# A change to a kernel

A Trainium2 kernel in raw Bass. Each change is traced through the code before it is run; then its result is given, and at the end why.

## The inputs

From the reference program:

~~~python
D_MODEL = 1024
BATCH = 1
SEQ = 512
DEPTH = 1
DN_HEADS = 8
DN_HEAD_DIM = 128
DN_DIM = DN_HEADS * DN_HEAD_DIM
DN_CHUNK = 64
CONV_WIDTH = 4
SGU_GROUPS = 8
SGU_GROUP_DIM = 128
SGU_DIM = SGU_GROUPS * SGU_GROUP_DIM
SGU_CHUNK = 128
N_GROUPS = 4
EXPERTS_PER_GROUP = 4
N_EXPERTS = N_GROUPS * EXPERTS_PER_GROUP
TOP_K_IN_GROUP = 2
EXPERT_FF = 256
DEEPNORM_ALPHA = (2.0 * DEPTH) ** 0.25
DEEPNORM_BETA = (8.0 * DEPTH) ** -0.25
LN_EPS = 1e-5
NORM_EPS = 1e-6
PROJ_SIZES = (3 * DN_DIM, DN_DIM, DN_HEADS, DN_HEADS, 2 * SGU_DIM, D_MODEL, D_MODEL)
PROJ_DIM = sum(PROJ_SIZES)
DEPTH_2 = 2
N_MIXERS = 2
BLOCK_Q = 128
EPS = 1e-6
FOX_HEADS = 16
FOX_HEAD_DIM = D_MODEL // FOX_HEADS
FOX_IN = 3 * D_MODEL + FOX_HEADS
FORGET_BIAS_INIT = 3.0
MLA_HEADS = 16
MLA_Q_RANK = 384
MLA_KV_RANK = 256
MLA_NOPE_DIM = 64
MLA_ROPE_DIM = 32
MLA_V_DIM = 64
MLA_QK_DIM = MLA_NOPE_DIM + MLA_ROPE_DIM
MLA_IN = MLA_Q_RANK + MLA_KV_RANK + MLA_ROPE_DIM
ROPE_THETA = 10000.0
D_EXPERT = 256
def setup_inputs(seed=0):
    out = dict(first_inputs(seed))
    for name, value in second_inputs(seed + 1).items():
        if name != "x":
            out[name + "_2"] = value
    return out
def setup_inputs(seed=0):
    import zlib
    import numpy as np
    out = dict(_drawn_inputs(seed))
    spreads = {}
    factors = {'sgu_ln_g': 3.916,
     'sgu_ln_b': 8.0,
     'router_group_b': 8.0,
     'router_expert_b': 8.0,
     'b_ada_2': 3.686,
     'mix_norm_2': 8.0,
     'ffn_norm_2': 3.396,
     'fox_q_norm_2': 8.0,
     'fox_k_norm_2': 8.0,
     'mla_q_lat_norm_2': 8.0,
     'mla_kv_lat_norm_2': 8.0,
     'mla_q_norm_2': 8.0,
     'mla_k_norm_2': 8.0,
     'moe_b_grp_2': 7.414,
     'moe_b_rt_2': 8.0}
    for name, (base, spread) in spreads.items():
        noise = np.random.default_rng([zlib.crc32(name.encode()), seed]).standard_normal(out[name].shape)
        drawn = base * np.exp(spread * noise) if base else spread * noise
        out[name] = __import__('jax').numpy.asarray(drawn.astype(out[name].dtype))
    for name, factor in factors.items():
        out[name] = (out[name] * factor).astype(out[name].dtype)
    return out
~~~

## The kernel

This version passes the check below. Parts that the changes do not touch are left out, as marked.

~~~python
from collections import namedtuple
from contextlib import ExitStack
import concourse.bass as bass
from concourse import mybir
ALU = mybir.AluOpType
ACT = mybir.ActivationFunctionType
F32 = mybir.dt.float32
I32 = mybir.dt.int32
X_AXIS = mybir.AxisListType.X
P = 128
BANK = 512
N_BANKS = 8
# ... lines 13 to 16 left out
        self.sem, self.made, self.at, self.due = sem, 0, 0, 0
    def begin(self, names, rounds=1):
        assert self.at == self.due, "a stage's steps have all been made"
        self.names, self.rounds, self.base, self.at = list(names), rounds, self.made, 0
# ... lines 21 to 25 left out
    def done(self, ins, name):
        assert self.names[self.at % len(self.names)] == name, (name, self.names[self.at % len(self.names)])
        self.at += 1
        ins.then_inc(self.sem, 1)
    def wait(self, eng, name, i=0):
        eng.wait_ge(self.sem, self.value(name, i))
# ... lines 32 to 38 left out
        self.turn = 1
# ... lines 40 to 62 left out
    def issue(self, sp, most=None):
# ... lines 64 to 74 left out
def build(nc, D, OUT, stop=None):
    S, DM = D["x"].shape[1], D["x"].shape[2]
    T = S // P
    KD = DM // P
    H = D["a_log"].shape[1]
# ... lines 80 to 92 left out
    with ctx:
# ... lines 94 to 97 left out
        bank = [ctx.enter_context(nc.psum_tensor(f"bank{i}", [P, BANK], F32)) for i in range(N_BANKS)]
        ident = sb("ident", [P, P])
        tri = sb("tri", [P, P])
        strict = sb("strict", [P, P])
        ones = sb("ones", [P, P])
# ... lines 103 to 106 left out
        work = sb("work", [P, 7 * 4096])
# ... lines 108 to 113 left out
        def bcast(ap, *shape):
            return ap.to_broadcast(list(shape))
        N_MAIN, N_EXTRA = NE, (2 * S - NE) // P
# ... lines 117 to 120 left out
        PE, AC, DV, PO = (Steps(sem(n)) for n in ("pe_steps", "act_steps", "dve_steps", "pool_steps"))
        loaded = sem("loaded")
        loads = [0]
        W = Weights(ring, [sem(f"slot{i}_landed") for i in range(RING)])
        def load(eng, dst, src):
            eng.dma_start(dst, src).then_inc(loaded, 16)
            loads[0] += 16
# ... lines 128 to 164 left out
        def stage(pe=(), act=(), dve=(), pool=(), rounds=1):
            for s, names in ((PE, pe), (AC, act), (DV, dve), (PO, pool)):
                s.begin(names, rounds)
# ... lines 168 to 170 left out
            pe_n = [("turned", t, h) for t in tiles for h in range(2)]
# ... lines 172 to 177 left out
                def _(pe):
                    for t in tiles:
                        if ready:
                            ready[0].wait(pe, ready[1] + (t,))
                        for h in range(2):
                            b = bank[2 * t + h]
                            for j in range(min(4, blocks - 4 * h)):
                                k = 4 * h + j
                                last = nc.tensor.transpose(b[:, j * P:(j + 1) * P], src[:, t, k * P:(k + 1) * P], ident[:, :])
                            PE.done(last, ("turned", t, h))
# ... lines 188 to 194 left out
                def _(act):
                    if prep:
                        prep("act", act)
                    keep(act, AC, lambda o, i: nc.scalar.activation(o, i, ACT.Copy), 0)
                @block.vector
                def _(dve):
                    if prep:
                        prep("dve", dve)
                    keep(dve, DV, lambda o, i: nc.vector.tensor_copy(o, i), 1)
                @block.gpsimd
                def _(pool):
                    if prep:
                        prep("pool", pool)
                @block.sync
                def _(sp):
                    if dma:
                        dma(sp)
                    W.issue(sp)
# ... lines 213 to 302 left out
                def _(act):
                    if by == "act":
                        take_away(act)
                @block.vector
                def _(dve):
                    if by == "dve":
                        take_away(dve)
                    for i in beside if by == "act" else ():
                        sum_slab(dve, i, beside)
                @block.sync
                def _(sp):
                    move_slabs(sp, beside, spread(slabs, len(widths)))
                    W.issue(sp)
# ... lines 316 to 338 left out
        stage(dve=links("zero", 1), pool=links("const", 6 + 3 * NL))
        with nc.Block() as block:
            @block.sync
            def _(sp):
                load(sp, resid[:, :, :], x_tok)
                load(sp, c_rows, D["c_2"][0].rearrange("(k p) -> k p", p=P))
                load(sp, conv_rows[NCR:NCR + SG, :], D["spatial_b"][0])
                load(sp, conv_rows[0:NCR, :], D["conv_w"][0].rearrange("w (b p) -> (w b) p", p=P))
                wait_loads(sp)
                W.issue(sp)
            @block.vector
            def _(dve):
                chain(DV, dve, "zero")(nc.vector.memset(buf[6][:, 3 * DM:4 * DM], 0.0))
# ... lines 352 to 374 left out
            def _(pe):
                n = conv_rows.shape[0]
                PE.done(nc.tensor.transpose(bank[2][:, 0:n], conv_rows, ident[0:n, 0:n]), "conv")
                PE.done(nc.tensor.transpose(bank[3][:, 0:KD], c_rows, ident[0:KD, 0:KD]), "c")
            @block.scalar
            def _(act):
                PE.wait(act, "conv")
                AC.done(nc.scalar.activation(small[:, 16:16 + conv_rows.shape[0]], bank[2][:, 0:conv_rows.shape[0]], ACT.Copy), "conv")
                PE.wait(act, "c")
                AC.done(nc.scalar.activation(c_cols, bank[3][:, 0:KD], ACT.Silu), "c")
# ... lines 385 to 391 left out
        stage([x for b in range(NB + 1) for x in ([("block", b)] if b < NB else []) + ([("turned", b - 1)] if b else [])],
              [(s, b) for b in range(NB) for s in ("silu", "kept")], dve_names)
# ... lines 394 to 417 left out
                        W.mark_used(chunk, PE.sem, PE.value(("block", b)))
# ... lines 419 to 435 left out
            def _(act):
                for b in range(NB):
                    DV.wait(act, ("tap3", b))
                    if b >= 2:
                        PE.wait(act, ("turned", b - 2))
                    AC.done(nc.scalar.activation(conv_out[b % 2], conv_acc[b % 2], ACT.Silu), ("silu", b))
                    PE.wait(act, ("turned", b))
                    dst = (q_tok, k_tok, vd_tok)[b // 8][:, :, (b % 8) * P:(b % 8 + 1) * P]
                    AC.done(nc.scalar.activation(dst, bank[4 + b % 4][:, :].rearrange("p (t n) -> p t n", t=T), ACT.Copy), ("kept", b))
            @block.gpsimd
            def _(pool):
                fills = [y_rows[i * P:(i + 1) * P, :] for i in range(N_MAIN, N_MAIN + N_EXTRA)]
                for i, rows_ in enumerate(fills):
                    PE.wait(pool, ("block", i * NB // len(fills)))
                    pool.dma_start(rows_, buf[6][:, 3 * DM:4 * DM]).then_inc(zero_filled, 16)
            @block.sync
            def _(sp):
                load(sp, ab_w, rows(w_in)[:, :, 4 * DN:UV_OFF])
                load(sp, small[:, 256:256 + H], D["a_log"].partition_broadcast(P))
                load(sp, small[:, 264:264 + H], D["dt_bias"].partition_broadcast(P))
                load(sp, sp_nat, D["spatial_w"][0].rearrange("g t s -> t g s"))
                load(sp, sgu_g, D["sgu_ln_g"].partition_broadcast(P))
                load(sp, sgu_b, D["sgu_ln_b"].partition_broadcast(P))
                wait_loads(sp)
                W.issue(sp)
# ... lines 461 to 508 left out
                    DV.done(nc.vector.tensor_scalar_add(ssq[i], ssq[i], EPS), ("eps", i))
# ... lines 510 to 514 left out
                DV.done(nc.vector.tensor_scalar(tmp_a, a_in, -1.0, None, ALU.mult), "neg")
# ... lines 516 to 530 left out
                            DV.done(nc.vector.scalar_tensor_tensor(out=v, in0=v, scalar=float(P) ** -0.5, in1=r, op0=ALU.mult, op1=ALU.mult), ("unit", i, t))
                        else:
                            DV.done(nc.vector.tensor_tensor(v, v, r, ALU.mult), ("unit", i, t))
# ... lines 534 to 555 left out
            def _(sp):
                move_slabs(sp, beside, [NA - 1] + spread(24, 3))
                W.issue(sp)
# ... lines 559 to 632 left out
                DV.done(nc.vector.tensor_scalar_add(vrstd, vmv[:, :, 1], LN_EPS), "eps")
# ... lines 634 to 638 left out
                    DV.done(nc.vector.scalar_tensor_tensor(out=x, in0=x, scalar=vrstd[:, t:t + 1], in1=sgu_b, op0=ALU.mult, op1=ALU.add), ("bias", t))
# ... lines 640 to 651 left out
                        DV.done(nc.vector.tensor_copy(gatedT[:, t - 1, 4:8, :], bank[1][:, :].rearrange("p (j n) -> p j n", j=4)), ("kept", t - 1))
# ... lines 653 to 669 left out
            def _(sp):
                move_slabs(sp, beside, spread(12, 2))
                W.issue(sp)
# ... lines 673 to 679 left out
        qk, negT, inv_t, inv = (heads(buf[5][:, i * DM:(i + 1) * DM]) for i in range(4))
# ... lines 681 to 687 left out
        HU = 2
        units = range(H // HU)
        pe_n = (["sums", "qT", "kT", "kbT"] + [("kk", u) for u in units] + [("qk", h) for h in halves] + [("t0", u) for u in units] +
                [(s, l, h) for l in LV for s in ("lev", "dinv") + (("turn",) if l < NL - 1 else ()) for h in units] +
                [(s, h) for s in ("ks", "qs") for h in halves] + [("vn", h) for h in halves] + [(s, h) for s in ("o", "s") for h in halves])
        ac_n = (["g", "e", "rest", "decay", ("qT", 0), ("qT", 1), ("kbT", 0), ("kbT", 1)] + [("t0", u) for u in units] +
                [(s, l, h) for l in LV for s in ("lev",) + (("turn",) if l < NL - 1 else ()) for h in units] + [("vn", h) for h in halves])
        dv_n = (["rest", "beg", ("diff", 0), ("diff", 1), "clip", "eye", ("kT", 0), ("kT", 1)] + [(s, u) for u in units for s in ("neg", "first")] +
                [("qk", h) for h in halves] + [("add", l, h) for l in LV for h in units] +
                [(s, h) for h in halves for s in ("rk", "r")] + [(s, h) for h in halves for s in ("oq", "o", "sg", "s")])
        po_n = ["kb", "vb", "kd", "causal"]
        stage(pe_n, ac_n, dv_n, po_n, rounds=T)
# ... lines 700 to 704 left out
        with nc.Block() as block:
# ... lines 706 to 871 left out
            def _(pool):
                nc.gpsimd.memset(state[:, :], 0.0).then_inc(state_zeroed, 1)
                for c in range(T):
# ... lines 875 to 885 left out
                    PO.done(nc.gpsimd.affine_select(out=qk, in_=qk, compare_op=ALU.is_ge, fill=0.0, base=0,
                                                    pattern=[[0, H], [1, P]], channel_multiplier=-1), "causal")
            @block.sync
            def _(sp):
                load(sp, sc[:, 128:256], D["dn_norm_g"].partition_broadcast(P))
                wait_loads(sp)
                W.issue(sp)
        def rms_stage(items, eps, scratch, then=None, at=0):
# ... lines 894 to 915 left out
                def _(act):
                    for j, (i, t) in enumerate(jobs):
                        if j >= 2:
                            DV.wait(act, ("ssq", j - 2))
                        AC.done(nc.scalar.activation(sq[j], items[i][0](t), ACT.Square), ("square", j))
                    for i, a in enumerate(all_of):
                        DV.wait(act, ("eps", i))
                        AC.done(nc.scalar.activation(a, a, ACT.Ln), ("log", i))
                    for i, a in enumerate(all_of):
                        AC.wait(act, ("log", i))
                        AC.done(nc.scalar.activation(a, a, ACT.Exp, scale=-0.5), ("inv", i))
# ... lines 927 to 933 left out
                        DV.done(nc.vector.tensor_scalar(a, a, 1.0 / items[i][2], eps, ALU.mult, ALU.add), ("eps", i))
# ... lines 935 to 939 left out
                            DV.done(nc.vector.tensor_tensor(x(t), x(t), bcast(st[j].unsqueeze(2), P, n, w), ALU.mult), ("unit", j))
# ... lines 941 to 951 left out
                def _(pool):
                    for j, (i, t) in enumerate(jobs):
                        x, n, w, gain, after = items[i]
                        DV.wait(pool, ("unit", j))
                        PO.done(nc.gpsimd.tensor_tensor(x(t), x(t), bcast(gain.unsqueeze(1), P, n, w), ALU.mult), ("gain", j))
                @block.sync
                def _(sp):
                    if then:
                        then(sp)
                        wait_loads(sp)
                    W.issue(sp)
# ... lines 963 to 1013 left out
        def moe(outT, gain, shift, gate_w, up_w, down_w, group_w, group_b, expert_w, expert_b, x_tok, late=None, mod=None):
# ... lines 1015 to 1044 left out
            ac_n = norm_acts(0) + [x for t in tiles for x in (norm_acts(t + 1) if t + 1 < T else []) + [("kept", t, 0), ("kept", t, 1)]] + ["gexp", "dif"]
            if gain is not None:
                dv_n = [x for t in tiles for x in [("drained", t), ("half0", t)]]
                dv_n += [x for t in tiles for x in [("drained", T + t), ("half1", t), ("mean", t), ("scaled", t), ("x", t)]]
            else:
                dv_n = [x for t in tiles for x in [("mid", t), ("drained", t)]]
# ... lines 1051 to 1062 left out
            root = small[:, 184:184 + T]
# ... lines 1064 to 1066 left out
            with nc.Block() as block:
                @block.sync
                def _(sp):
                    load(sp, rw[:, :, 0:NG], rows(group_w))
                    load(sp, rw[:, :, NG:nrt], rows(expert_w))
                    load(sp, rb[:, 0:NG], group_b.partition_broadcast(P))
                    load(sp, rb[:, NG:nrt], expert_b.partition_broadcast(P))
                router_loads = loads[0]
                @block.tensor
                def _(pe):
# ... lines 1077 to 1088 left out
                    def turn(t):
# ... lines 1090 to 1156 left out
                def _(dve):
# ... lines 1158 to 1191 left out
                            DV.done(V.scalar_tensor_tensor(out=x_tok[:, t, :], in0=resid[:, t, :], scalar=r_, in1=sc2, op0=ALU.mult, op1=ALU.mult), ("scaled", t))
# ... lines 1193 to 1195 left out
                    dve.wait_ge(loaded, router_loads)
                    PO.wait(dve, ("const", N_CONST - 1))
# ... lines 1198 to 1266 left out
                def _(pool):
                    link = chain(PO, pool, "const")
                    G = nc.gpsimd
# ... lines 1270 to 1285 left out
                def _(sp):
                    for t in tiles:
                        if t in (0, 3):
                            W.issue(sp, 2)
                        DV.wait(sp, ("x", t))
                        sp.dma_start(x_rows[t * P:(t + 1) * P, :], x_tok[:, t, :]).then_inc(x_stored, 16)
# ... lines 1292 to 1375 left out
                def _(sp):
                    W.issue(sp)
                    assert W.issued == ids[4]
                    W.issued += 2 * NE - 4
                    if mod is not None:
                        DV.wait(sp, ("weight", N_WEIGHT - 1))
                        modulation_loads(sp, mod)
                    if late:
                        late(sp)
# ... lines 1385 to 1435 left out
                def _(dve):
# ... lines 1437 to 1446 left out
                    def body(e, par, pair, first=False, early=False, last=False):
# ... lines 1448 to 1455 left out
                        if mod is not None and BIAS_AT <= e < BIAS_AT + 4:
                            i = e - BIAS_AT
                            part = ada_sum[32 * i:32 * i + 1, i * B_ADA:(i + 1) * B_ADA]
                            dve.wait_ge(loaded, mod_loads)
                            DV.done(nc.vector.tensor_tensor(part, part, b_ada[32 * i:32 * i + 1, :], ALU.add), ("bias", i))
# ... lines 1461 to 1484 left out
            with nc.Block() as block:
# ... lines 1486 to 1518 left out
                def _(act):
                    def body(x):
                        e = act.value_load(ctl[0:1, bass.ds(x, 1)], min_val=0, max_val=NE - 1)
                        row = bass.ds(x * P + N_MAIN * P, P)
# ... lines 1523 to 1535 left out
                        act.dma_start(y_rows[row, :], yg[0]).then_inc(E_out, 16)
# ... lines 1537 to 1566 left out
        ROW_OF = [(sc2, 4, 0), (sc2, 4, 1), (sh2, 3, 0), (sh2, 3, 1), (g2row, 5, 0), (g2row, 5, 1), (g1row, 2, 0), (g1row, 2, 1)]
# ... lines 1568 to 1570 left out
        class Combine:
# ... lines 1572 to 1602 left out
            def sums(self, pe):
                def row(i):
# ... lines 1605 to 1608 left out
                pe.wait_ge(loaded, self.rows.mod_loads)
# ... lines 1610 to 1619 left out
            def turn(self, pe, t, banks):
                pe.wait_ge(AC.sem, AC.value(("normed", t)))
                if t:
                    pe.wait_ge(AC.sem, AC.value(("kept", t - 1, 3)))
                    pe.wait_ge(DV.sem, DV.value(("kept", t - 1, 7)))
# ... lines 1625 to 1629 left out
            def keep_rows(self, act):
                for t in range(T) if self.ln else ():
                    AC.done(nc.scalar.activation(resid[:, t, :], resid[:, t, :], ACT.Copy, scale=ALPHA), ("alpha", t))
                for i in range(2, len(ROW_OF)):
                    act.wait_ge(PE.sem, PE.value(("row", i)))
# ... lines 1635 to 1641 left out
            def norm(self, act, t):
                r = self.root[:, t:t + 1]
                act.wait_ge(DV.sem, DV.value(("bias", t) if self.ln else ("add", t, 1)))
# ... lines 1645 to 1649 left out
                act.wait_ge(AC.sem, AC.value(("root", t)))
                AC.done(nc.scalar.activation(y_in[2 * t], resid[:, t, :], ACT.Copy, scale=r), ("normed", t))
            def keep_act(self, act, t, b):
                act.wait_ge(PE.sem, PE.value(("turned", t, 0)))
                act.wait_ge(DV.sem, DV.value("sc1"))
                for k in range(4):
                    AC.done(nc.scalar.activation(featT[:, k, t * P:(t + 1) * P], b[:, k * P:(k + 1) * P], ACT.Identity,
                                                 scale=sc_cols[:, k:k + 1], bias=sh_cols[:, k:k + 1]), ("kept", t, k))
            def keep_dve(self, dve, t, b):
                dve.wait_ge(PE.sem, PE.value(("turned", t, 1)))
# ... lines 1660 to 1663 left out
            def scales(self, dve):
                for h in range(2):
                    dve.wait_ge(PE.sem, PE.value(("row", h)))
# ... lines 1667 to 1678 left out
                        dve.wait_ge(DV.sem, DV.value(("add", t, 0)))
                    dve.wait_ge(gathered[2 * t + i], 16 * (self.rows.nth + 1))
                    DV.done(nc.vector.scalar_tensor_tensor(out=x, in0=y_in[2 * t + i], scalar=w[:, t:t + 1], in1=x, op0=ALU.mult, op1=ALU.add), ("add", t, i))
                if self.ln:
                    dve.wait_ge(DV.sem, DV.value(("add", t, 1)))
# ... lines 1684 to 1692 left out
                DV.done(nc.vector.scalar_tensor_tensor(out=x, in0=x, scalar=r, in1=ln2_b, op0=ALU.mult, op1=ALU.add), ("bias", t))
        rows_a = moe(yT, buf[4][:, 0:DM], buf[4][:, DM:2 * DM], D["expert_w_gate"][0], D["expert_w_up"][0], D["expert_w_down"][0],
                     D["router_group_w"][0], D["router_group_b"], D["router_expert_w"][0], D["router_expert_b"], resid, late=ln2_loads, mod=0)
        NHB = D["fox_b_f_2"].shape[1]
        T4 = lambda a, n: a.rearrange("p (t n) -> p t n", t=T)
        h_tok2 = T4(work[:, 0:T * DM], DM)
        def attention(dk, q_at, k_at, v_at, qT_at, q_root, k_gain, cumT=None):
            wq = NHB * dk
            q, k = (T4(work[:, a:a + T * wq], wq) for a in (q_at, k_at))
            v = T4(work[:, v_at:v_at + T * DM], DM)
            G = NHB // 2
            dkp = max(dk, 96)
            DVH = DM // NHB
# ... lines 1706 to 1717 stand in the diff
                        for h in hd:
                            for i, x in enumerate((q, k)):
                                if h >= 4:
                                    (AC, DV)[i].wait(pe, ("kept", i, h - 4))
                                c = (grp * G + h) * dk
                                for t in range(T):
                                    last = nc.tensor.transpose(bank[2 * (h % 4) + i][0:dk, t * P:(t + 1) * P], x[:, t, c:c + dk], ident[:, :])
                                PE.done(last, ("turn", i, h))
                    @block.scalar
                    def _(act):
                        for h in hd:
                            PE.wait(act, ("turn", 0, h))
                            AC.done(nc.scalar.activation(turned[0][0:dk, h, :], bank[2 * (h % 4)][0:dk, :], ACT.Copy), ("kept", 0, h))
                    @block.vector
                    def _(dve):
                        for h in hd:
                            PE.wait(dve, ("turn", 1, h))
                            DV.done(nc.vector.tensor_scalar(turned[1][0:dk, h, :], bank[2 * (h % 4) + 1][0:dk, :], k_gain[0:dk, :], None, ALU.mult),
# ... lines 1736 to 1857 stand in the diff
        def experts_b(l, outT):
            return moe(outT, None, None, D["moe_w_gate_2"][l], D["moe_w_up_2"][l], D["moe_w_down_2"][l], D["moe_w_grp_2"][l], D["moe_b_grp_2"][l:l + 1, :],
                D["moe_w_rt_2"][l], D["moe_b_rt_2"][l:l + 1, :], h_tok2, mod=l + 1 if l == 0 else None)
# ... lines 1861 to 1867 stand in the diff
        NR = T * NHB
        roots = [small[:, 0:NR], small[:, 192:192 + NR]]
        gains = small[0:FD, 256:258]
        k_gain = small[:, 258:259]
        squares = [work[:, 4 * 4096 + i * BANK:4 * 4096 + (i + 1) * BANK] for i in range(4)]
        HPC = BANK // FD
# ... lines 1874 to 1879 left out
        F_AT, CUM_AT, TURN_AT, Q_AT, K_AT = 8, 12, 16, 9, 17
# ... lines 1881 to 1885 left out
        pe_n = cb_a.sum_names() + cb_a.turn_names(0) + [("sum", 0, 0)] + cb_a.turn_names(1) + [("sum", 1, 0), ("sum", 0, 1)] + cb_a.turn_names(2)
        pe_n += [("sum", 1, 1), ("sum", 0, 2)] + cb_a.turn_names(3) + [("sum",) + jobs[j] for j in range(5, 8)]
        ac_n = cb_a.row_names() + cb_a.ln_root_names(0) + cb_a.norm_names(0) + cb_a.ln_root_names(1) + cb_a.keep_names(0, 0) + cb_a.norm_names(1)
        ac_n += job_acts(0) + cb_a.ln_root_names(2) + cb_a.keep_names(1, 0) + cb_a.norm_names(2) + job_acts(1) + cb_a.ln_root_names(3) + job_acts(2)
        ac_n += cb_a.keep_names(2, 0) + cb_a.norm_names(3) + job_acts(3) + job_acts(4) + cb_a.keep_names(3, 0) + job_acts(5) + job_acts(6) + job_acts(7)
        dv_n = cb_a.first_names() + cb_a.add_names(0) + cb_a.ln_names(0) + cb_a.add_names(1) + cb_a.keep_names(0, 1) + cb_a.ln_names(1) + cb_a.add_names(2)
        dv_n += cb_a.keep_names(1, 1) + cb_a.ln_names(2) + cb_a.add_names(3) + cb_a.ln_names(3) + cb_a.keep_names(2, 1) + cb_a.keep_names(3, 1) + ["k_gain"]
        for j, job in enumerate(jobs):
            if j >= 8:
                pe_n += ["f"] if j == F_AT else ["cum"] if j == CUM_AT else ["cumT"] if j == TURN_AT else []
                pe_n += [("sum",) + job]
                ac_n += job_acts(j)
            ac_n += ["exp", "log"] if j == F_AT else ["cum"] if j == CUM_AT else ["cumT"] if j == TURN_AT else []
# ... lines 1899 to 1908 stand in the diff
                W.issue(sp, 2)
                load(sp, gains[:, 0:1], D["fox_q_norm_2"].rearrange("o p -> p o"))
                load(sp, gains[:, 1:2], D["fox_k_norm_2"].rearrange("o p -> p o"))
                PE.wait(sp, ("row", len(ROW_OF) - 1))
                load(sp, wf, rows(D["fox_w_in_2"][0])[:, :, 3 * DM:3 * DM + NHB])
                load(sp, bf, D["fox_b_f_2"].partition_broadcast(P))
            f_loads = loads[0]
            @block.tensor
            def _(pe):
                def forget():
                    pe.wait_ge(loaded, f_loads)
# ... lines 1920 to 1930 left out
                def turn_sums():
                    AC.wait(pe, "cum")
# ... lines 1933 to 1935 left out
                def job(j):
# ... lines 1937 to 1942 left out
                    if j < 8 and n == 0:
                        AC.wait(pe, ("kept", t, 3))
                        DV.wait(pe, ("kept", t, 7))
# ... lines 1946 to 1951 left out
                AC.wait(pe, ("row", len(ROW_OF) - 1))
# ... lines 1953 to 1966 left out
            def _(act):
                nc.scalar.preload_act_table_set("natural_log_exp_and_others")
                def drain(j):
# ... lines 1970 to 1975 left out
                    AC.done(nc.scalar.activation(qkv_f[n // 2][:, t, span(n % 2)], f_bank(j)[:, :], ACT.Copy), ("drained", j))
# ... lines 1977 to 1994 left out
                for j in range(5, len(jobs)):
                    drain(j)
                    if j == F_AT:
                        DV.wait(act, "abs")
                        AC.done(nc.scalar.activation(f_abs, f_abs, ACT.Exp), "exp")
                        AC.wait(act, "exp")
                        AC.done(nc.scalar.activation(f_abs, f_abs, ACT.Ln, bias=1.0), "log")
                    if j == CUM_AT:
                        PE.wait(act, "cum")
# ... lines 2004 to 2011 stand in the diff
                        AC.done(nc.scalar.activation(roots[i], roots[i], ACT.Ln), ("qk_log", i))
                        AC.wait(act, ("qk_log", i))
                        AC.done(nc.scalar.activation(roots[i], roots[i], ACT.Exp, scale=-0.5), ("qk_root", i))
            @block.vector
            def _(dve):
                cb_a.scales(dve)
# ... lines 2018 to 2029 left out
                dve.wait_ge(loaded, f_loads)
                DV.done(nc.vector.tensor_tensor(k_gain[0:FD, :], gains[:, 0:1], gains[:, 1:2], ALU.mult), "k_gain")
                for j, (n, t) in enumerate(jobs):
# ... lines 2033 to 2036 left out
                    if j == F_AT:
# ... lines 2038 to 2040 left out
                        DV.done(nc.vector.tensor_scalar(f_abs, f_in, -1.0, None, ALU.mult), "neg")
                        DV.wait(dve, "neg")
                        DV.done(nc.vector.tensor_tensor(f_abs, f_abs, f_in, ALU.min), "abs")
                        DV.done(nc.vector.tensor_scalar(f_in, f_in, 0.0, None, ALU.min), "low")
                    if j == F_AT + 1:
                        AC.wait(dve, "log")
                        DV.wait(dve, "low")
                        DV.done(nc.vector.tensor_tensor(f_log, f_in, f_abs, ALU.subtract), "f")
                    if j in (Q_AT - 1, K_AT - 1):
                        i = 0 if j == Q_AT - 1 else 1
                        DV.wait(dve, ("ssq", j - 1))
                        DV.done(nc.vector.tensor_scalar(roots[i], roots[i], 1.0 / FD, EPS, ALU.mult, ALU.add), ("eps", i))
# ... lines 2053 to 2076 stand in the diff
        ROPE = LAT - QR - KR
        NOPE, HALF = QK - ROPE, ROPE // 2
        WQ = NHB * QK
        V0, QT0 = 2 * T * WQ, 2 * T * WQ + 4096
        q_m, k_m = (T4(work[:, i * T * WQ:(i + 1) * T * WQ], WQ) for i in range(2))
        v_m = T4(work[:, V0:V0 + 4096], DM)
        lat = T4(work[:, QT0:QT0 + T * LAT], LAT)
# ... lines 2084 to 2098 left out
        q_root, k_root = small[:, 0:T * NHB], small[:, 192:192 + T * NHB]
        kv_ssq, rope_ssq, q_ssq, kv_inv, kv_inv2, q_inv, q_inv2 = (small[:, 256 + 4 * i:256 + 4 * i + T] for i in range(7))
        lat_gain = small[:, 284:284 + KQ + KK]
        k_gain, gain_k = small[:, 290:291], small[:, 291:292]
# ... lines 2103 to 2121 left out
        pe_n = cb_b.sum_names() + cb_b.turn_names(0) + [("lat", 0, 0)] + cb_b.turn_names(1) + [("lat", 1, 0), ("turned_lat", 0, 0), ("lat", 0, 1), ("turned_lat", 1, 0)]
# ... lines 2123 to 2125 left out
        ac_n = cb_b.row_names() + cb_b.norm_names(0) + cb_b.keep_names(0, 0) + cb_b.norm_names(1) + cb_b.norm_names(2) + lat_names[0](0) + cb_b.keep_names(1, 0)
# ... lines 2127 to 2134 left out
        dv_n = cb_b.first_names() + cb_b.add_names(0) + cb_b.add_names(1) + cb_b.keep_names(0, 1) + cb_b.add_names(2) + cb_b.keep_names(1, 1) + cb_b.add_names(3)
# ... lines 2136 to 2148 left out
        with nc.Block() as block:
# ... lines 2150 to 2164 left out
            def _(pe):
                def latent(i, t):
# ... lines 2167 to 2172 left out
                    if i == 0:
                        AC.wait(pe, ("kept", t, 3))
                        DV.wait(pe, ("kept", t, 7))
# ... lines 2176 to 2189 left out
                AC.wait(pe, ("row", len(ROW_OF) - 1))
# ... lines 2191 to 2240 left out
            def _(act):
# ... lines 2242 to 2279 left out
                for i, (inv, eps) in enumerate(((kv_inv, "kv_eps"), (q_inv, "q_eps"))):
                    DV.wait(act, eps)
# ... lines 2282 to 2312 left out
            def _(dve):
# ... lines 2314 to 2327 left out
                dve.wait_ge(loaded, all_loads)
                keep_turned(0, 0)
                keep_turned(1, 0)
                DV.done(V.tensor_tensor(k_gain[0:QK, :], k_gain[0:QK, :], gain_k[0:QK, :], ALU.mult), "k_gain")
                DV.wait(dve, "k_gain")
# ... lines 2333 to 2335 left out
                PO.wait(dve, ("freq", HALF - 1))
# ... lines 2337 to 2377 left out
                def unit(t):
# ... lines 2379 to 2420 left out
                DV.done(V.scalar_tensor_tensor(out=T4(q_root, NHB), in0=T4(q_root, NHB), scalar=QK ** -0.5, in1=per_t(q_inv), op0=ALU.mult, op1=ALU.mult), "q_root")
            @block.gpsimd
            def _(pool):
                cb_b.gather(pool)
                link = chain(PO, pool, "freq")
                for i in range(HALF):
                    link(nc.gpsimd.memset(freq[:, i:i + 1], 10000.0 ** (-i / HALF)))
            @block.sync
            def _(sp):
                W.issue(sp)
# ... lines 2431 to 2433 left out
        stage(dve=[x for t in range(T) for x in cb_c.add_names(t)])
# ... lines 2435 to 2437 left out
            def _(pool):
                cb_c.gather(pool)
            @block.vector
            def _(dve):
                for t in range(T):
                    cb_c.add(dve, t)
            @block.sync
            def _(sp):
                for t in range(T):
                    DV.wait(sp, ("add", t, 1))
                    sp.dma_start(OUT[0][t * P:(t + 1) * P, :], resid[:, t, :]).then_inc(stored, 16)
                sp.wait_ge(stored, 16 * T)
# ... lines 2450 to 2463 left out
~~~

## The check

Each version is built for the chip and then run in the instruction-level simulator with its race detector on. The run must end, and the outputs must be finite and agree with the reference within bounds. A version can fail by a data race, a semaphore race, a deadlock, NaN or inf, wrong values, a read of memory that it has not written, or a refusal by the build. The simulator fills memory that was never written with NaN and refuses most reads of bytes that still belong to an earlier tile.

## Change 1, to the kernel above

~~~diff
--- before.py
+++ after.py
@@ -1706,12 +1706,14 @@
             scr = featT[:, :, :].rearrange("p k s -> p (k s)")
             sx = [scr[:, i * BANK:(i + 1) * BANK] for i in (0, 1, 2, 7)]
             pT = [scr[:, (3 + i) * BANK:(4 + i) * BANK].rearrange("p (s n) -> p s n", s=T) for i in range(2)]
-            cb = [scr[:, (5 + i) * BANK:(6 + i) * BANK] for i in range(2)]
+            mask = scr[:, 5 * BANK:5 * BANK + P]
             mx, rs = small[:, 64:128], small[:, 128:192]
             for grp in range(2):
                 hd = range(G)
                 turned = [work[0:dkp, qT_at + i * G * S:qT_at + (i + 1) * G * S].rearrange("p (h s) -> p h s", h=G) for i in range(2)]
-                stage([("turn", i, h) for h in hd for i in range(2)], [("kept", 0, h) for h in hd], [("kept", 1, h) for h in hd])
+                cum = cumT is not None
+                stage([("turn", i, h) for h in hd for i in range(2)], [("kept", 0, h) for h in hd], [("kept", 1, h) for h in hd],
+                      ((["ones", "pad"] if cum else []) + ["mask0", "mask"] if grp == 0 else []))
                 with nc.Block() as block:
                     @block.tensor
                     def _(pe):
@@ -1736,122 +1738,114 @@
                                     ("kept", 1, h))
                     @block.gpsimd
                     def _(pool):
-                        if dkp > dk and grp == 0:
-                            for i in range(2):
-                                nc.gpsimd.memset(turned[i][dk:dkp, :, :], 0.0)
+                        if grp == 0:
+                            if cum:
+                                PO.done(nc.gpsimd.memset(turned[0][dk:dkp, :, :], 1.0), "ones")
+                                PO.wait(pool, "ones")
+                                PO.done(nc.gpsimd.memset(turned[1][dk:dkp, :, :], 0.0), "pad")
+                                PO.wait(pool, "pad")
+                            PO.done(nc.gpsimd.memset(mask, 0.0), "mask0")
+                            PO.wait(pool, "mask0")
+                            PO.done(nc.gpsimd.affine_select(out=mask, in_=mask, compare_op=ALU.is_ge, fill=-3.0e38, base=0, pattern=[[-1, P]], channel_multiplier=1), "mask")
+                    @block.sync
+                    def _(sp):
+                        if cum:
+                            if grp == 0:
+                                PO.wait(sp, "pad")
+                            for h in hd:
+                                load(sp, turned[1][dk:dk + 1, h, :], cumT[grp * G + h:grp * G + h + 1, :])
+                cum_loads = loads[0]
                 units = [(h, t) for h in hd for t in range(T)]
-                cum_at = {max(0, T * h - 1): h for h in hd}
                 N = len(units)
-                pe_n, cum = [], cumT is not None
-                for i in range(N + 4):
+                TURN_LAG, PV_LAG, O_LAG = 3, 4, 6
+                pe_n, ac_n, dv_n = [], [], []
+                for i in range(N + PV_LAG):
+                    pe_n += [("S", i)] if i < N else []
+                    pe_n += [("turn", i - TURN_LAG)] if TURN_LAG <= i < N + TURN_LAG else []
+                    pe_n += [("pv", i - PV_LAG)] if i >= PV_LAG else []
+                for i in range(N + 1):
+                    ac_n += [("exp", i)] if i < N else []
+                    ac_n += [("pT", i - 1)] if i else []
+                head_at = {T * h + T - 1 + O_LAG: h for h in hd}
+                for i in range(N + O_LAG):
                     if i < N:
-                        pe_n += [("C", units[i][0])] if cum and units[i][1] == 0 else []
-                        pe_n += [("S", i)]
-                    pe_n += [("turn", i - 3)] if 3 <= i < N + 3 else []
-                    pe_n += [("pv", i - 4)] if i >= 4 else []
-                ac_n, dv_n = [], []
-                for i in range(N + 1):
-                    if i < N:
-                        ac_n += [("C", cum_at[i])] if cum and i in cum_at else []
-                        ac_n += [("exp", i)]
-                    if i:
-                        ac_n += [("pT", i - 1)]
-                for i in range(N + 4):
-                    if i < N:
-                        dv_n += [("scaled", i)]
-                    if 1 <= i <= N:
-                        dv_n += [("neg", i - 1)]
-                    if i >= 4:
-                        dv_n += [("inv", i - 4), ("o", i - 4)]
-                stage(pe_n, ac_n, dv_n, [("masked", i) for i in range(N)])
+                        dv_n += [("mask", i), ("neg", i)] + ([] if q_root is None else [("scaled", i)])
+                    if i in head_at:
+                        dv_n += [("inv", head_at[i]), ("o", head_at[i])]
+                stage(pe_n, ac_n, dv_n)
                 with nc.Block() as block:
                     @block.tensor
                     def _(pe):
-                        for i in range(N + 4):
+                        if cum:
+                            pe.wait_ge(loaded, cum_loads)
+                        for i in range(N + PV_LAG):
                             if i < N:
                                 h, t = units[i]
-                                if cum and t == 0:
-                                    if h >= 2:
-                                        AC.wait(pe, ("C", h - 2))
-                                    hg = grp * G + h
-                                    PE.done(nc.tensor.matmul(bank[6 + h % 2][:, :], bcast(ident[:, hg:hg + 1], P, P), cumT, start=True, stop=True), ("C", h))
-                                if i >= 2:
-                                    DV.wait(pe, ("scaled", i - 2))
-                                PE.done(nc.tensor.matmul(bank[i % 2][:, 0:(t + 1) * P], turned[0][:, h, t * P:(t + 1) * P],
+                                if i >= 4:
+                                    AC.wait(pe, ("exp", i - 4))
+                                PE.done(nc.tensor.matmul(bank[i % 4][:, 0:(t + 1) * P], turned[0][:, h, t * P:(t + 1) * P],
                                                          turned[1][:, h, 0:(t + 1) * P], start=True, stop=True), ("S", i))
-                            if 3 <= i < N + 3:
-                                j = i - 3
+                            if TURN_LAG <= i < N + TURN_LAG:
+                                j = i - TURN_LAG
                                 AC.wait(pe, ("exp", j))
                                 if j >= 2:
                                     AC.wait(pe, ("pT", j - 2))
                                 for s in range(units[j][1] + 1):
-                                    last = nc.tensor.transpose(bank[2 + j % 2][:, s * P:(s + 1) * P], sx[j % 4][:, s * P:(s + 1) * P], ident[:, :])
+                                    last = nc.tensor.transpose(bank[4 + j % 2][:, s * P:(s + 1) * P], sx[j % 4][:, s * P:(s + 1) * P], ident[:, :])
                                 PE.done(last, ("turn", j))
-                            if i >= 4:
-                                j = i - 4
+                            if i >= PV_LAG:
+                                j = i - PV_LAG
                                 h, t = units[j]
                                 AC.wait(pe, ("pT", j))
-                                if j >= 2:
-                                    DV.wait(pe, ("o", j - 2))
+                                if t == 0 and h >= 2:
+                                    DV.wait(pe, ("o", h - 2))
                                 c = (grp * G + h) * DVH
                                 for s in range(t + 1):
-                                    last = nc.tensor.matmul(bank[4 + j % 2][:, 0:DVH], pT[j % 2][:, s, :], v[:, s, c:c + DVH], start=(s == 0), stop=(s == t))
+                                    last = nc.tensor.matmul(bank[6 + h % 2][:, t * DVH:(t + 1) * DVH], pT[j % 2][:, s, :], v[:, s, c:c + DVH], start=(s == 0), stop=(s == t))
                                 PE.done(last, ("pv", j))
                     @block.scalar
                     def _(act):
                         for i in range(N + 1):
                             if i < N:
-                                if cum and i in cum_at:
-                                    h = cum_at[i]
-                                    PE.wait(act, ("C", h))
-                                    if h >= 2:
-                                        DV.wait(act, ("scaled", 4 * (h - 2) + 3))
-                                    AC.done(nc.scalar.activation(cb[h % 2], bank[6 + h % 2][:, :], ACT.Copy), ("C", h))
-                                DV.wait(act, ("neg", i))
-                                e = sx[i % 4][:, 0:(units[i][1] + 1) * P]
-                                AC.done(nc.scalar.activation(e, e, ACT.Exp, bias=mx[:, i:i + 1], accum_out=rs[:, i:i + 1]), ("exp", i))
+                                h, t = units[i]
+                                n = (t + 1) * P
+                                DV.wait(act, ("neg" if q_root is None else "scaled", i))
+                                if i >= 4:
+                                    PE.wait(act, ("turn", i - 4))
+                                at = t * NHB + grp * G + h
+                                AC.done(nc.scalar.activation(sx[i % 4][:, 0:n], bank[i % 4][:, 0:n], ACT.Exp, bias=mx[:, i:i + 1],
+                                                             scale=1.0 if q_root is None else q_root[:, at:at + 1], accum_out=rs[:, i:i + 1]), ("exp", i))
                             if i:
                                 j = i - 1
                                 n = units[j][1] + 1
                                 PE.wait(act, ("turn", j))
                                 if j >= 2:
                                     PE.wait(act, ("pv", j - 2))
-                                AC.done(nc.scalar.activation(pT[j % 2][:, 0:n, :], bank[2 + j % 2][:, 0:n * P].rearrange("p (s n) -> p s n", s=n), ACT.Copy), ("pT", j))
+                                AC.done(nc.scalar.activation(pT[j % 2][:, 0:n, :], bank[4 + j % 2][:, 0:n * P].rearrange("p (s n) -> p s n", s=n), ACT.Copy), ("pT", j))
                     @block.vector
                     def _(dve):
-                        for i in range(N + 4):
+                        for i in range(N + O_LAG):
                             if i < N:
                                 h, t = units[i]
-                                n = (t + 1) * P
-                                root = q_root[:, t * NHB + grp * G + h:t * NHB + grp * G + h + 1]
+                                d = bank[i % 4][:, t * P:(t + 1) * P]
                                 PE.wait(dve, ("S", i))
-                                if i >= 4:
-                                    PE.wait(dve, ("turn", i - 4))
-                                if cum:
-                                    AC.wait(dve, ("C", h))
-                                    DV.done(nc.vector.scalar_tensor_tensor(out=sx[i % 4][:, 0:n], in0=bank[i % 2][:, 0:n], scalar=root, in1=cb[h % 2][:, 0:n],
-                                                                           op0=ALU.mult, op1=ALU.subtract), ("scaled", i))
-                                else:
-                                    DV.done(nc.vector.tensor_scalar(sx[i % 4][:, 0:n], bank[i % 2][:, 0:n], root, None, ALU.mult), ("scaled", i))
-                            if 1 <= i <= N:
-                                j = i - 1
-                                PO.wait(dve, ("masked", j))
-                                DV.done(nc.vector.reduce_max(mx[:, j:j + 1], sx[j % 4][:, 0:(units[j][1] + 1) * P], X_AXIS, negate=True), ("neg", j))
-                            if i >= 4:
-                                j = i - 4
-                                h, t = units[j]
-                                AC.wait(dve, ("exp", j))
-                                DV.done(nc.vector.reciprocal(rs[:, j:j + 1], rs[:, j:j + 1]), ("inv", j))
-                                PE.wait(dve, ("pv", j))
-                                DV.wait(dve, ("inv", j))
+                                DV.done(nc.vector.tensor_tensor(d, d, mask, ALU.add), ("mask", i))
+                                DV.wait(dve, ("mask", i))
+                                DV.done(nc.vector.reduce_max(mx[:, i:i + 1], bank[i % 4][:, 0:(t + 1) * P], X_AXIS, negate=True), ("neg", i))
+                                if q_root is not None:
+                                    at = t * NHB + grp * G + h
+                                    DV.wait(dve, ("neg", i))
+                                    DV.done(nc.vector.tensor_tensor(mx[:, i:i + 1], mx[:, i:i + 1], q_root[:, at:at + 1], ALU.mult), ("scaled", i))
+                            if i in head_at:
+                                h = head_at[i]
+                                r = rs[:, T * h:T * (h + 1)]
+                                AC.wait(dve, ("exp", T * h + T - 1))
+                                DV.done(nc.vector.reciprocal(r, r), ("inv", h))
+                                PE.wait(dve, ("pv", T * h + T - 1))
+                                DV.wait(dve, ("inv", h))
                                 c = (grp * G + h) * DVH
-                                DV.done(nc.vector.tensor_scalar(k[:, t, c:c + DVH], bank[4 + j % 2][:, 0:DVH], rs[:, j:j + 1], None, ALU.mult), ("o", j))
-                    @block.gpsimd
-                    def _(pool):
-                        for i, (h, t) in enumerate(units):
-                            DV.wait(pool, ("scaled", i))
-                            d = sx[i % 4][:, t * P:(t + 1) * P]
-                            PO.done(nc.gpsimd.affine_select(out=d, in_=d, compare_op=ALU.is_ge, fill=-3.0e38, base=0, pattern=[[-1, P]], channel_multiplier=1), ("masked", i))
+                                DV.done(nc.vector.tensor_tensor(k[:, :, c:c + DVH], bank[6 + h % 2][:, 0:T * DVH].rearrange("p (t n) -> p t n", t=T),
+                                                                bcast(r.unsqueeze(2), P, T, DVH), ALU.mult), ("o", h))
             oT2 = work[:, qT_at:qT_at + KD * S].rearrange("p (k s) -> p k s", k=KD)
             transpose_stage(k[:, :, 0:DM], oT2)
             return oT2
@@ -1861,7 +1855,7 @@
         FD = DM // NHB
         qkv_f = [T4(work[:, i * 4096:(i + 1) * 4096], DM) for i in range(3)]
         F0 = 5 * 4096
-        cumT = work[:, F0:F0 + S]
+        cumT = work[0:NHB, F0:F0 + S]
         wf = work[:, F0 + 512:F0 + 512 + KD * NHB].rearrange("p (k n) -> p k n", k=KD)
         bf = work[:, F0 + 640:F0 + 640 + NHB]
         f_in, f_abs, f_log, f_cum = (work[:, F0 + 672 + i * 64:F0 + 736 + i * 64] for i in range(4))
@@ -1899,10 +1893,10 @@
             ac_n += [("qk_log", 0), ("qk_root", 0)] if j == Q_AT else [("qk_log", 1), ("qk_root", 1)] if j == K_AT else []
             dv_n += [("ssq", j)] if j < NQK else []
             dv_n += ["in", "neg", "abs", "low"] if j == F_AT else ["f"] if j == F_AT + 1 else []
-            dv_n += [("eps", 0)] if j == Q_AT - 1 else ["scale"] if j == Q_AT + 1 else []
-            dv_n += [("eps", 1)] if j == K_AT - 1 else [("unit", t) for t in range(T)] if j == K_AT + 1 else []
+            dv_n += [("eps", 0)] if j == Q_AT - 1 else ["scale"] + [("unit", 0, t) for t in range(T)] if j == Q_AT + 1 else []
+            dv_n += [("eps", 1)] if j == K_AT - 1 else [("unit", 1, t) for t in range(T)] if j == K_AT + 1 else []
             dv_n += slab_names(part(j))
-        stage(pe_n, ac_n, dv_n, ["zero"])
+        stage(pe_n, ac_n, dv_n)
         with nc.Block() as block:
             @block.sync
             def _(sp):
@@ -2004,8 +1998,7 @@
                         AC.done(nc.scalar.activation(f_cum, bank[0][:, NR:2 * NR], ACT.Copy), "cum")
                     if j == TURN_AT:
                         PE.wait(act, "cumT")
-                        PO.wait(act, "zero")
-                        AC.done(nc.scalar.activation(cumT[0:NHB, :], bank[0][0:NHB, :], ACT.Copy), "cumT")
+                        AC.done(nc.scalar.activation(cumT, bank[0][0:NHB, :], ACT.Copy, scale=-1.0), "cumT")
                     if j in (Q_AT, K_AT):
                         i = 0 if j == Q_AT else 1
                         DV.wait(act, ("eps", i))
@@ -2053,24 +2046,24 @@
                     if j == Q_AT + 1:
                         AC.wait(dve, ("qk_root", 0))
                         DV.done(nc.vector.tensor_scalar(roots[0], roots[0], FD ** -0.5, None, ALU.mult), "scale")
-                    if j == K_AT + 1:
-                        AC.wait(dve, ("qk_root", 1))
+                        DV.wait(dve, "scale")
+                    if j in (Q_AT + 1, K_AT + 1):
+                        i = 0 if j == Q_AT + 1 else 1
+                        AC.wait(dve, ("qk_root", i))
                         for u in range(T):
-                            v = qkv_f[1][:, u, :].rearrange("p (h n) -> p h n", h=NHB)
-                            DV.done(nc.vector.tensor_tensor(v, v, bcast(roots[1][:, u * NHB:(u + 1) * NHB].unsqueeze(2), P, NHB, FD), ALU.mult), ("unit", u))
+                            v = qkv_f[i][:, u, :].rearrange("p (h n) -> p h n", h=NHB)
+                            DV.done(nc.vector.tensor_tensor(v, v, bcast(roots[i][:, u * NHB:(u + 1) * NHB].unsqueeze(2), P, NHB, FD), ALU.mult), ("unit", i, u))
                     for i in part(j):
                         sum_slab(dve, i, beside)
             @block.gpsimd
             def _(pool):
                 cb_a.gather(pool)
-                PE.wait(pool, ("row", len(ROW_OF) - 1))
-                PO.done(nc.gpsimd.memset(cumT, 0.0), "zero")
             @block.sync
             def _(sp):
                 DV.wait(sp, ("add", T - 1, 1))
                 move_slabs(sp, beside, spread(SLABS, 6))
                 W.issue(sp)
-        oT2 = attention(FD, 0, 4096, 8192, 3 * 4096, roots[0], k_gain, cumT)
+        oT2 = attention(FD, 0, 4096, 8192, 3 * 4096, None, k_gain, cumT)
         rows_b = experts_b(0, oT2)
         QK = D["mla_q_norm_2"].shape[1]
         LAT = D["mla_w_in_2"].shape[2]
~~~

### Trace

1. The diff, in order.
- `cb` goes; `mask = scr[:, 5*BANK:5*BANK+P]`, 128 columns of `featT`.
- Turn stage: Pool steps "ones", "pad", "mask0", "mask". SP loads `cumT` rows into row `dk` of `turned[1]`. `cum_loads` is added.
- Main stage: S in banks 0-3, transposes in banks 4-5, PV in banks 6-7 with four `t` slices. DVE masks in PSUM, ACT exponentiates from PSUM. The C matmul, C copies and Pool block go.
- `cumT` shrinks to NHB rows and is negated. q gets the DVE steps `("unit", 0, t)`. The "zero" memset goes, and FoX passes `q_root=None`.

2. Sizes: T=4, NHB=16, G=8, DVH=64, N=32. FoX has dk=64 and dkp=96; MLA has dk=dkp=96.

3. Is the algebra kept? The old FoX score was `S*root - cb`. Now q is multiplied by `roots[0]`, which already carries `FD ** -0.5`. Partitions 64-95 of `turned[0]` hold 1.0. Row 64 of `turned[1]` holds -cum and rows 65-95 hold 0. The 96-row contraction gives q·k·root - cum, the same value. k_gain touches only `turned[1][0:dk]`, so it does not scale the cum row. For MLA, `scale=q_root` with bias -max(S)·q_root equals the old form while q_root is positive. It comes from `Exp(-0.5*log)` times positive factors, or the like.

4. Who writes the padding before PE reads it? In grp 0 Pool does "ones", waits, does "pad", waits. SP runs `PO.wait(sp, "pad")` before its eight loads, so zeros cannot land over cum. ACT and DVE write partitions 0-63 only. Turned occupies columns 12288-20479 and `cumT` starts at 20480, so they do not overlap. PE runs `pe.wait_ge(loaded, cum_loads)` with the whole total, sixteen per load, so sharing one semaphore among eight DMAs is safe: only the full total satisfies it. The Trainium skill's DMA page warns of partial counts, and none is awaited.

5. Does grp 1 reload too early? The new loads have no wait of their own on PE's grp 0 matmuls. They sit in a later Block, as do ACT's rewrites of `turned[0]`. PE's wait in grp 0 also proves that the earlier loads landed before that Block closed. Ones and zeros in the other rows are untouched between groups. Both DMA sides are [1, 512].

6. Is the mask right and still alive? Pattern -1 with multiplier 1 keeps 0 where p - j >= 0 and otherwise fills -3e38, with a wait on "mask0" in between. Slots 0, 1, 2, 7 hold sx, 3 and 4 hold pT, and slot 5 is the mask alone; nothing printed overwrites it between groups. In MLA slot 5 was formerly unused here. Lines defining other MLA views are left out; the printed attention code needs no `featT` content at that point.

7. Step names. Pool: ones, pad, mask0, mask for FoX; mask0, mask for MLA; empty in grp 1, since the conditional covers the whole sum. Main DVE order is mask, neg, optional scaled, then inv and o at i=4h+9. The last is h=7 at 37, and the loop ends at 37. PE and ACT lists match their loops.

8. Banks 0-3. S(0..3) need no wait. S(4) waits exp(0), which waited on neg(0) or scaled(0), so bank 0 has been left by DVE and ACT. At i=17, bank 1: DVE waits S(17), masks columns t·P of the diagonal block, waits, then reduces. ACT then reads. PE meanwhile writes banks 2, 3, 0. S(31) waits exp(27). DVE's PSUM operand is single and fp32, the mask being in SBUF.

9. sx and pT. exp(i) waits turn(i-4) for its sx slot. turn(j) waits exp(j) and pT(j-2) for bank 4+j%2. pT(j) waits turn(j) and pv(j-2). pv(j) waits pT(j). Each reuse has an edge.

10. Banks 6-7. Do four start=True groups in one bank damage one another? The groups run one after another on disjoint columns. The Trainium skill's PSUM page says first_mm clears bits, not data, so finished slices survive. DVE reads after pv(4h+3). Head h+2 waits o(h) at its t=0. While DVE reads bank 6, PE may only be in bank 7.

11. Can this lock up? pv(4h) runs at PE trip 4h+4 and waits o(h-2), made at DVE trip 4h+1. That trip needs S(4h+1) and pv(4h-5) of PE trip 4h-1, both earlier. For h=2: pv(8) at trip 12, o(0) at DVE trip 9, pv(3) at trip 7. ACT at exp(i), pT(i-1) needs turn(i-1) at PE trip i+2, whose S(i+2) needs exp(i-2). No cycle. The tail trips 32-37 have only older waits.

12. Statistics. rs columns 4h..4h+3 are units of head h; the reciprocal waits exp(4h+3), and o waits inv. mx is multiplied only after waiting neg. Output goes to k columns grp·512+64h; grp 1's k columns begin at 512 (FoX) or 768 (MLA), so k not yet turned survives grp 0.

13. Does -3e38 produce inf? S + (-3e38) stays finite in PSUM. In MLA a q_root above about 1.13 would overflow inside the affine to -inf; the Trainium skill's ScalarE page gives exp(-Inf) = 0, so on the chip the stored result and the sum remain right.

14. q scaling in the projection stage. eps 0 came after ssq(7), so all eight q jobs were squared, and ACT makes ("qk_root", 0) after drain(9), so all eight were drained. The list has "scale" then four units at j=10, and ("unit", 1, t) at j=18. Without "zero", every row of `cumT` still read is one of the 16 that ACT writes; no reader of the others remains.

15. Forecast: the riskiest new access is the DMA into row 64 of `turned[1]`, closed by `PO.wait(sp, "pad")` and `pe.wait_ge(loaded, cum_loads)`. Nothing found fails; the residual doubt is the overflow inside the MLA exponent and the unprinted uses of `featT`. The version is expected to pass.

Verdict before the run: it passes the check (chance of passing: 87 in 100).

### Result

The version passed the check. It also gave the right result on a Trainium2 chip.

## Why change 1 passed

A near version failed with a data race:

~~~text
RaceCondition: Serialization hazard (Pool instruction with Q7 core 0 writing SBUF partitions 64-79 then Pool instruction with Q7 core 4 writing SBUF partitions 64-79): the earlier instruction is Pool instruction #102 and engine Pool is only synchronized with Pool instructions through #100 when the current instruction issues; two Q7 cores both reading, or both writing, the same 16 SBUF partitions at the same time can corrupt data and hang the Pool engine (seen on trn2 hardware). Make the Pool engine wait for the earlier instruction's completion before it issues the current one.
Earlier instruction:
[cut]
~~~

From that version to this one:

~~~diff
--- before.py
+++ after.py
@@ -1714,5 +1714,5 @@
                 cum = cumT is not None
                 stage([("turn", i, h) for h in hd for i in range(2)], [("kept", 0, h) for h in hd], [("kept", 1, h) for h in hd],
-                      (["pad", "mask0", "mask"] if grp == 0 else []))
+                      ((["ones", "pad"] if cum else []) + ["mask0", "mask"] if grp == 0 else []))
                 with nc.Block() as block:
                     @block.tensor
@@ -1741,8 +1741,7 @@
                         if grp == 0:
                             if cum:
-                                nc.gpsimd.memset(turned[0][dk:dkp, :, :], 1.0)
+                                PO.done(nc.gpsimd.memset(turned[0][dk:dkp, :, :], 1.0), "ones")
+                                PO.wait(pool, "ones")
                                 PO.done(nc.gpsimd.memset(turned[1][dk:dkp, :, :], 0.0), "pad")
-                            else:
-                                PO.done(nc.gpsimd.memset(mask[0:1, :], 0.0), "pad")
                                 PO.wait(pool, "pad")
                             PO.done(nc.gpsimd.memset(mask, 0.0), "mask0")
~~~

The easiest place to break is the Pool sequence before the mask. For FoX, `nc.gpsimd.memset(turned[0][dk:dkp, :, :], 1.0)` and the "pad" memset start at partition 64, so core 0 writes 64-79. `nc.gpsimd.memset(mask, 0.0)` starts at 0, so there core 4 writes 64-79. The tensors are disjoint, yet two cores write the same 16 partitions.

In the near version the only `PO.wait(pool, "pad")` stood in the `else` branch, so the FoX path reached the mask memset unwaited. The message fits: core 0 then core 4 on 64-79, Pool synchronized only through #100 while the earlier instruction is #102. The earlier instruction is cut; it is likely one of the two start-64 memsets, which one is not shown.

Here `PO.wait(pool, "ones")` and `PO.wait(pool, "pad")` make both padding memsets complete before the mask memset issues. The "pad" wait is the boundary where the core map changes; both padding memsets start at 64 and use the same map. The rule comes from the message, with the core count taken from the operand's start partition. The Trainium skill's GPSIMD page supports the base: consecutive Pool instructions are no barrier between cores. This version also gave the right result on the chip.

The trace in hindsight. The forecast was right. Step 4 quoted the deciding waits ("does "ones", waits, does "pad", waits") but drew a conclusion only from SP's wait on "pad", that zeros cannot land over cum. It never compared the start-64 memsets with the start-0 mask memset, and step 15 named the DMA into row 64 as riskiest, so the real hazard was not closed for its own reason.

Step 5 leans on the Block boundary, step 6 on left-out MLA views, and step 3 on unprinted factors ("or the like"). The passing run and the chip result settle, for the tested inputs, step 15's doubts on the MLA exponent and `featT`.

To carry over. When a change adds Pool compute instructions whose operands start at different partitions, map each Q7 core from the operand's start and check for a completion wait wherever different cores touch the same 16 partitions, even in disjoint tensors.
